# A change to a kernel

A Trainium2 kernel in raw Bass. Each change is traced through the code before it is run; then its result is given, and at the end why.

## The inputs

From the reference program:

~~~python
D_MODEL = 1024
BATCH = 1
SEQ = 512
DEPTH = 2
CHUNK = 64
HEAD_DIM = 64
ATT_HEADS = 6
ATT_WIDTH = ATT_HEADS * HEAD_DIM
ATT_LEFT_CHUNKS = 8
ATT_BAND = (ATT_LEFT_CHUNKS + 1) * CHUNK
REL_CLIP = 128
CONV_WIDTH = D_MODEL // 4
CONV_KERNEL = 31
RET_HEADS = 6
RET_WIDTH = RET_HEADS * HEAD_DIM
D_MIX = ATT_WIDTH + CONV_WIDTH + RET_WIDTH
D_IN = 3 * ATT_WIDTH + 2 * CONV_WIDTH + 4 * RET_WIDTH
SPLITS = (ATT_WIDTH, 2 * ATT_WIDTH, 3 * ATT_WIDTH,
          3 * ATT_WIDTH + 2 * CONV_WIDTH,
          3 * ATT_WIDTH + 2 * CONV_WIDTH + RET_WIDTH,
          3 * ATT_WIDTH + 2 * CONV_WIDTH + 2 * RET_WIDTH,
          3 * ATT_WIDTH + 2 * CONV_WIDTH + 3 * RET_WIDTH)
D_FF = 4 * D_MODEL
ROPE_BASE = 10000.0
EPS = 1e-6
NEG_INF = -1e30
DEPTH_2 = 1
N_HEADS = 8
V_DIM = 2 * HEAD_DIM
ROPE_THETA = 10000.0
Q_BLOCK = 128
SSM_GROUP = 16
SSM_GROUPS = 32
SSM_WIDTH = SSM_GROUP * SSM_GROUPS
SSM_STATE = 64
DT_MIN = 0.001
DT_MAX = 0.1
D_FF_2 = 2816
CONV_WIDTH_2 = 3
def setup_inputs(seed=0):
    out = dict(first_inputs(seed))
    for name, value in second_inputs(seed + 1).items():
        if name != "x":
            out[name + "_2"] = value
    return out
def setup_inputs(seed=0):
    import zlib
    import numpy as np
    out = dict(_drawn_inputs(seed))
    spreads = {}
    factors = {'norm_mlp_pre': 2.988,
     'norm_mlp_post': 3.139,
     'conv_ln_g': 3.327,
     'conv_ln_b': 3.584,
     'norm1_gain_2': 8.0,
     'q_norm_gain_2': 8.0,
     'k_norm_gain_2': 8.0,
     'lambda_q1_2': 8.0,
     'lambda_k1_2': 8.0,
     'lambda_q2_2': 64.0,
     'lambda_k2_2': 64.0,
     'subln_gain_2': 28.855,
     'ssm_a_re_2': 64.0,
     'ssm_a_im_2': 64.0,
     'ssm_log_dt_2': 64.0,
     'ssm_b_re_2': 64.0,
     'ssm_b_im_2': 64.0,
     'ssm_c_re_2': 64.0,
     'ssm_c_im_2': 64.0,
     'b_glu_2': 36.384,
     'norm2_gain_2': 7.668,
     'conv_b_2': 7.76}
    for name, (base, spread) in spreads.items():
        noise = np.random.default_rng([zlib.crc32(name.encode()), seed]).standard_normal(out[name].shape)
        drawn = base * np.exp(spread * noise) if base else spread * noise
        out[name] = __import__('jax').numpy.asarray(drawn.astype(out[name].dtype))
    for name, factor in factors.items():
        out[name] = (out[name] * factor).astype(out[name].dtype)
    return out
~~~

## The kernel

This version passes the check below. Parts that the changes do not touch are left out, as marked.

~~~python
from contextlib import ExitStack
import numpy as np
import concourse.bass as bass
from concourse import mybir
ALU = mybir.AluOpType
ACT = mybir.ActivationFunctionType
AX_X = mybir.AxisListType.X
F32 = mybir.dt.float32
F32R = mybir.dt.float32r
P = 128
T = 512
NT = T // P
D = 1024
KD = D // P
EPS = 1e-6
DEPTH = 2
HD = 64
# ... lines 18 to 21 left out
CB = CW // P
# ... lines 23 to 26 left out
KU = UNIT // GROUP
# ... lines 28 to 35 left out
MASKED = 8e30
# ... lines 37 to 41 left out
LC = dict(g_mlp=0, g_next=KD, g_mix_post=2 * KD, g_mlp_post=3 * KD, conv_w=4 * KD, conv_b=4 * KD + CB * TAPS)
LC["ln_g"] = LC["conv_b"] + CB
LC["ln_b"] = LC["ln_g"] + CB
N_LC = LC["ln_b"] + CB
SC, _n = {}, 0
for _name, _w in (("g0", KD), ("g2", KD), ("qg", 1), ("kg", 1), ("subln", 1), ("a_re", NS), ("a_im", NS),
                  ("log_dt", NS), ("d", 4), ("b_glu", 4), ("conv", N_UP2 * 16)):
    SC[_name] = _n
# ... lines 50 to 62 left out
SUB = 4
N_SUB = T // SUB
# ... lines 65 to 70 left out
    act_step=8, free0=2, free1=2, free2=2, free3=2, free4=4, free5=4, free6=4, free7=4, full0=2,
    full1=2, full2=2, full3=2, full4=4, full5=4, full6=4, full7=4, h_hi=8, h_lo=8, half_done=2,
    split_ready=8, w_loaded0=64, w_loaded1=64)
PER_PASS_2 = dict(
    dve_step=8, free0=2, free1=2, free2=2, free3=2, free4=4, free5=4, free6=4, free7=4, full0=2,
    full1=2, full2=2, full3=2, full4=4, full5=4, full6=4, full7=4, h32=4, h_hi=4, h_lo=4, half_done=2,
    silu2=4, split_ready=6, tap0=8, up_scaled=8, w_loaded0=96, w_loaded1=96)
PER_LAYER = dict(
# ... lines 79 to 81 left out
    full7=20, gate_sig=2, h_hi=32, h_lo=32, half_done=18, in_scaled=3, layer_loaded=16, normed=5,
# ... lines 83 to 87 left out
    def at(self, name):
        return self.base.get(name, 0) + self.n.get(name, 0)
    def up(self, name, k=1):
        self.n[name] = self.n.get(name, 0) + k
        return self.at(name)
# ... lines 93 to 132 left out
        m.bank = [ctx.enter_context(nc.psum_tensor(f"bank{i}", [P, T], F32)) for i in range(8)]
# ... lines 134 to 152 left out
SEMAPHORES = [
# ... lines 154 to 190 left out
    "pool_step",
    "skip_added",
    "gate_ready",
    "probs_turned", "att_turned",
# ... lines 195 to 201 stand in the diff
    "added",
    "result_ready",
] + [f"full{i}" for i in range(8)] + [f"free{i}" for i in range(8)]
class Memory:
    pass
def memory(nc):
    top = [nc.sbuf_base]
    def put(name, shape, dt=F32, at=None):
        size = 4 * int(np.prod(shape[1:]))
        if at is None:
            at = (top[0] + 63) // 64 * 64
            top[0] = at + size
        assert at + size <= nc.sbuf_usable_end, (name, at + size, nc.sbuf_usable_end)
        return nc.alloc_sbuf_tensor_at(name, shape, dt, offset=at)
# ... lines 216 to 218 left out
    m.act_hi = put("act_hi", [P, KD, T], F32R)
    m.act_lo = put("act_lo", [P, KD, T], F32R)
    m.raw = [put(f"raw{i}", [P, UNIT]) for i in range(2)]
    m.w_hi = [put(f"w_hi{i}", [P, UNIT], F32R) for i in range(2)]
    m.w_lo = [put(f"w_lo{i}", [P, UNIT], F32R) for i in range(2)]
    m.cmat = put("cmat", [P, 5, P])
    m.ident, m.avg256, m.blk64, m.avg128, m.rot = (m.cmat[:, i, :] for i in range(5))
# ... lines 226 to 231 stand in the diff
    m.small = put("small", [P, 40])
    m.tmul = put("tmul", [P, TURN_A + TURN_B])
    m.std, m.rstd_post, m.rstd = m.small[:, 0:4], m.small[:, 4:8], m.small[:, 8:12]
    m.nmax, m.rowsum, m.rcp = m.small[:, 12:16], m.small[:, 16:20], m.small[:, 20:24]
    m.lam = m.small[:, 24:32]
    m.eps_col = m.small[:, 32:36]
    m.par = put("par", [P, N_PAR, NS])
    m.rrow = put("rrow", [P, T])
    m.sin_t, m.cos_t = (put(f"turn_table{i}", [P, NS, TURN_A + TURN_B]) for i in range(2))
    top[0] = (top[0] + 63) // 64 * 64
# ... lines 242 to 245 left out
    def ar(name, shape, kb, dt=F32):
        return put(name, shape, dt, at=arena + int(kb * 1024))
# ... lines 248 to 268 left out
    m.q2 = ar("q2", [P, KD, T], 0)
    m.k2 = ar("k2", [P, KD, T], 16)
# ... lines 271 to 280 left out
    m.ctab = [put("ctab0", [P, SUB, NS, 32], at=late_at - 8192), ar("ctab1", [P, SUB, NS, 32], 84)]
    m.ctab_end = [ar(f"ctab_end{i}", [P, NS, 32], 32 + 2 * i) for i in range(2)]
    m.taps = ar("taps", [P, SUB, 4, P], 76)
    m.w = [put(f"w{i}", [P, T], at=x_at + 2048 * i) for i in range(3)]
    m.state = [put(f"state{i}", [P, 4, N_SUB], at=x_at + 2048 * (3 + i)) for i in range(2)]
# ... lines 286 to 293 stand in the diff
    m.gates = ar("gates", [P, KD, T], 56)
    m.v2 = put("v2", [P, NT, D], at=x_at)
    m.s_hi, m.s_lo = (ar(f"sum{i}", [P, 4, T], 72 + 8 * i, F32R) for i in range(2))
    m.att = [ar(f"att{i}", [P, T], 32 + 2 * i) for i in range(4)] + [ar(f"att{4 + i}", [P, T], 88 + 2 * i) for i in range(3)] + [m.cos]
    m.pt2 = [put("pt2_0", [P, T], at=late_at), m.sin]
    m.o_root, m.o_square = (put(name, [P, T], at=late_at + 2048 * (1 + i)) for i, name in enumerate(("o_root", "o_square")))
    m.mask = put("mask", [P, T], at=late_at + 2048 * 3)
    return m
def loads(sp, a, m, s, out):
# ... lines 303 to 306 left out
    sp.dma_start(m.scol[:], a["scol"]).then_inc(s["const_loaded"], 16)
    beside = []
    def load(*parts):
# ... lines 310 to 312 left out
        for to, of in parts:
            sp.dma_start(to(m.raw[slot]), of).then_inc(s[f"w_loaded{slot}"], 16)
# ... lines 315 to 323 left out
    def layer(l):
        def bias_table(h):
            sp.dma_start(m.bias_table[bass.ds(l, 1), h].rearrange("a (p r) -> p (a r)", p=P),
                         a["bias_row"][bass.ds(l, 1), h].to_broadcast([P, N_BIAS])).then_inc(s["table_made"], 16)
# ... lines 328 to 345 left out
        def up(g, _):
            column_group(a["w_up"], l, g * GROUP)
# ... lines 348 to 357 left out
    for to, of in ((m.b_pow[:, 0], a["bmat"]), (m.braw[:], a["braw"]), (m.rope[:], a["rope2"]),
                   (m.lam4[:].rearrange("p r d -> p (r d)"), a["lam4"].to_broadcast([P, 4 * HD]))):
        sp.dma_start(to, of).then_inc(s["table_loaded"], 16)
# ... lines 361 to 375 left out
    def up(g, _):
        for r in range(0, D, KU * P):
            load(*[(into(KU, GROUP, i * G2, G2), rows(a["w_up_2"], 0, r, KU, g * G2 + i * D_FF_2, G2)) for i in range(2)])
# ... lines 379 to 385 left out
def low_parts(pool, m, s):
# ... lines 387 to 427 left out
    def link(ins):
        ins.then_inc(s["pool_step"], 1)
        pool.wait_ge(s["pool_step"], c.up("pool_step"))
# ... lines 431 to 497 left out
    def turns(b):
        shape = [P, 4, TURN_A, TURN_B]
        wide = lambda x: x[:].rearrange("p (s a b) -> p s a b", s=4, a=TURN_A)
        sin, cos, both = wide(m.sin_n[b % 2]), wide(m.cos_n[b % 2]), wide(m.both)
        of = slice(4 * b, 4 * b + 4)
# ... lines 503 to 542 left out
def products(pe, m, s):
    c = Counts()
    bank = m.bank
# ... lines 546 to 550 left out
    def fill(b):
        pe.wait_ge(s[f"free{b}"], c.up(f"free{b}"))
# ... lines 553 to 559 left out
    def accumulate(b, o, pairs, first, last, end):
# ... lines 561 to 563 left out
        for n, ((lh, ll, rh, rl), i) in enumerate(steps):
            mm = pe.matmul(o, ll if i == 2 else lh, rl if i == 1 else rh,
# ... lines 566 to 600 left out
    def mean_columns(b):
# ... lines 602 to 604 left out
        for t in range(NT):
            for part, x in enumerate((m.sums, m.squares[(KD - 1) % 4])):
                mm = pe.matmul(bank[b][:, t:t + 1], x[:, t * P:(t + 1) * P], m.per_d, start=(part == 0), stop=(part == 1))
        mm.then_inc(s[f"full{b}"], 1)
    def spread_rows(b, column):
# ... lines 610 to 612 left out
        for t in range(NT):
            mm = pe.matmul(bank[b][:, t * P:(t + 1) * P], column[:, t:t + 1].to_broadcast([P, P]), m.ident, start=True, stop=True)
# ... lines 615 to 625 left out
    def first_group(pieces=False):
        for b in range(4):
            fill(b)
        for k in range(KD):
# ... lines 630 to 639 left out
            for b in range(4):
# ... lines 641 to 645 left out
                for i in range(3):
                    mm = pe.matmul(bank[b][:], (wl if i == 2 else wh)[:, k % KU, cols], (m.act_lo if i == 1 else m.act_hi)[:, k, :],
# ... lines 648 to 652 left out
    def one(b, lhsT, rhs, o=None):
        fill(b)
        pe.matmul(bank[b][:] if o is None else o, lhsT, rhs, start=True, stop=True).then_inc(s[f"full{b}"], 1)
    def head(h):
        return slice(HD * (h % 2), HD * (h % 2) + HD)
    def rotate(n):
        src, b = (m.rqT, n) if n < B3 else (m.rkT, n - B3)
        one(TURN_BANK, m.rot, src[:, b, :])
    def retention():
        for i in range(RETENTION_STEPS):
            if LAG <= i < PAIR_STEPS + LAG:
# ... lines 664 to 668 left out
                for comp in range(2):
                    h = 2 * p + comp
                    mm = pe.matmul(bank[b][head(h), j * P:T], m.rv[:, j, h * HD:(h + 1) * HD], m.pr[:, 2 * (i % 2) + comp, 0:T - j * P],
# ... lines 672 to 685 left out
    def attention(i):
        if turned(i):
# ... lines 688 to 693 left out
            for kc in range(t + 1):
                mm = pe.transpose(bank[6][:, kc * P:(kc + 1) * P], m.pr[:, 2 * (step % 2) + comp, kc * P:(kc + 1) * P], m.ident)
            mm.then_inc(s["full6"], 1)
        if valued(i) is not None:
# ... lines 698 to 702 left out
            for kc in range(t + 1):
                for comp in range(2):
                    h = 2 * p + comp
                    mm = pe.matmul(bank[7][head(h), t * P:(t + 1) * P], m.v[:, kc, h * HD:(h + 1) * HD],
# ... lines 707 to 724 left out
    def conv_norm(i):
        for stage in CONV_NORM.get(i, ()):
            if stage in (MEAN, VARIANCE):
# ... lines 728 to 730 left out
                for k in range(CB):
                    mm = pe.matmul(bank[CONV_BANK][:], m.avg256, m.conv[:, k, :] if stage == MEAN else m.sig[:, k, :],
# ... lines 733 to 767 left out
        def up(g, i):
            if isinstance(g, int) and g == 0:
                first_group()
            else:
                feature_major(4)
# ... lines 773 to 787 left out
    def spread():
# ... lines 789 to 791 left out
        for blk in range(4):
            for q in range(4):
                for part, row in ((0, POW_RE), (1, POW_IM)):
                    mm = pe.matmul(bank[4 + part][strips[q], blk * P:(blk + 1) * P],
                                   m.par[:, row, 4 * blk + q:4 * blk + q + 1].to_broadcast([P, 32]), m.ident, start=True, stop=True)
                    if blk == 3 and q == 3:
                        mm.then_inc(s[f"full{4 + part}"], 1)
    def short_response():
        fill(6)
        pe.wait_ge(s["ctab_made"], 1)
        for blk in range(4):
            for part, table in enumerate(m.ctab):
                for q in range(4):
                    i = 4 * blk + q
                    mm = pe.matmul(bank[6][strips[q], blk * P:(blk + 1) * P], m.braw[:, part, i, :], table[:, 0:SUB, i, :],
                                   start=(part == 0), stop=(part == 1))
        mm.then_inc(s["full6"], 1)
    def sums_in(blk):
# ... lines 810 to 814 left out
        for r in range(4):
            for j in range(SUB):
                for part in range(2):
                    q = (r + part) % 4
                    mm = pe.matmul(bank[4 + part][:, q * P:(q + 1) * P], m.b_pow[strips[q], SUB - 1 - j, part, blk, :],
                                   m.uT[strips[q], blk, j * N_SUB:(j + 1) * N_SUB], start=(j == 0), stop=(j == SUB - 1))
                    if j == SUB - 1:
                        mm.then_inc(s["strip_done" if r < 3 else f"full{4 + part}"], 1)
            if r < 3:
                pe.wait_ge(s["strip_done"], c.up("strip_done", 2))
    def sums_out(blk):
# ... lines 826 to 833 left out
        for j in range(SUB):
            for part in range(2):
                table = m.ctab[part][:, j + 1] if j < SUB - 1 else m.ctab_end[part][:]
                for q in range(4):
# ... lines 838 to 853 stand in the diff
        for blk in range(4):
            if p == SUMS_IN_AT[blk]:
# ... lines 856 to 864 stand in the diff
    for t in range(NT):
        mm = pe.matmul(bank[7][:, t * P:(t + 1) * P], m.eps_col[:, t:t + 1].to_broadcast([P, P]), m.ident, start=True, stop=True)
    mm.then_inc(s["full7"], 1)
# ... lines 868 to 879 left out
    def gate_piece(n):
        blk, half = gate_part(n)
# ... lines 882 to 888 left out
    pe.wait_ge(s["q_ready"], c.up("q_ready", 2 * KD))
    n_steps = N_HEADS * NT
    for i in range(ATT_STEPS):
        if i < n_steps:
            h, t = divmod(i, NT)
            for comp in range(2):
                half = slice(HD * comp, HD * comp + HD)
                one(4 + comp, m.q2[half, h, t * P:(t + 1) * P], m.k2[half, h, 0:(t + 1) * P], bank[4 + comp][:, 0:(t + 1) * P])
        if 3 <= i < n_steps + 3:
# ... lines 898 to 901 left out
            for kc in range(t + 1):
                mm = pe.transpose(bank[to][:, kc * P:(kc + 1) * P], m.att[(i - 3) % 4][:, kc * P:(kc + 1) * P], m.ident)
            mm.then_inc(s[f"full{to}"], 1)
# ... lines 905 to 907 left out
        if 4 <= i < n_steps + 4:
# ... lines 909 to 912 left out
            for kc in range(t + 1):
                mm = pe.matmul(bank[7][:, t * P:(t + 1) * P], m.v2[:, kc, h * P:(h + 1) * P],
                               m.pt2[(i - 4) % 2][:, kc * P:(kc + 1) * P], start=(kc == 0), stop=(kc == t))
            if t == NT - 1:
                mm.then_inc(s["full7"], 1)
# ... lines 918 to 923 left out
    def up(g, i):
        if isinstance(g, int) and g == 0:
            first_group()
        else:
            feature_major(4)
# ... lines 929 to 936 left out
TURN_BANKS, O_MEAN = (6, 3), 2
ATT_STEPS = N_HEADS * NT + 6
GATE_STEPS = [*range(27), 28, 29, 30, 32, 33]
def gate_part(n):
    unit, part = divmod(n, 4)
    within, half = divmod(part, 2) if n < 28 else (part % 2, part // 2)
# ... lines 943 to 971 left out
MEAN, CENTER, VARIANCE, ROOT, SCALE, SPLIT = range(6)
# ... lines 973 to 976 left out
CONV_BANK = 3
# ... lines 978 to 982 left out
def norm_steps(i):
    return [(stage, item) for item, begin in enumerate(NORM_BEGINS, 1) for stage, after in enumerate(NORM_STAGES)
            if begin + after + (LATE if stage == SPLIT and item < B3 else 0) == i]
def norm_tiles(m, item):
    x = m.qT if item == 2 else m.kT
# ... lines 988 to 1000 stand in the diff
SUMS_IN_AT, SUMS_OUT_AT = (8, 12, 16, 20), (14, 18, 22, 26)
STATES_AT = ((9, 10, 11), (13, 14, 15), (17, 18, 19), (21, 22, 23))
GELU_AT = 32
# ... lines 1004 to 1011 left out
def functions(act, a, m, s):
# ... lines 1013 to 1019 left out
    bank = m.bank
# ... lines 1021 to 1023 left out
    def use(*banks):
        for b in banks:
            c.up(f"full{b}")
            c.up(f"free{b}")
    def full(b):
        use(b)
        act.wait_ge(s[f"full{b}"], c.at(f"full{b}"))
    def freed(b):
        act.wait_ge(s[f"free{b}"], c.at(f"free{b}"))
    def link(ins, name="act_step"):
        ins.then_inc(s[name], 1)
        act.wait_ge(s[name], c.up(name))
    def hi(done=None, n=UNIT, dmas=1):
# ... lines 1037 to 1043 left out
        act.activation(m.w_hi[slot][:, 0:n], m.raw[slot][:, 0:n], ACT.Copy).then_inc(s["w_hi"], 1)
    def evac(b, to, func=ACT.Copy, n=T, **kw):
        full(b)
        act.activation(to, bank[b][:, 0:n], func, **kw).then_inc(s[f"free{b}"], 1)
    def inverse_root(b, y, yy, eps=m.eps):
        full(b)
        link(act.activation(y, bank[b][:], ACT.Ln, bias=eps))
        link(act.activation(y, y, ACT.Exp, scale=-0.5))
        act.activation(yy, y, ACT.Square).then_inc(s["rough_root"], 1)
    def square(n, x):
        if n >= 4:
            act.wait_ge(s["squares_added"], c.at("squares_added") + max(1, n - 4))
        act.activation(m.squares[n % 4][:], x, ACT.Square).then_inc(s["squares_made"], 1)
        if n == KD - 1:
            c.up("squares_added", KD - 2)
    def root(b):
        full(b)
        act.activation(m.std, bank[b][:, 0:NT], ACT.Sqrt, bias=m.eps).then_inc(s[f"free{b}"], 1)
# ... lines 1062 to 1064 left out
    def rates():
        par = m.par
        act.activation(par[:, DT, :], m.scol[:, SC["log_dt"]:SC["log_dt"] + NS], ACT.Exp).then_inc(s["param_act"], 1)
        act.wait_ge(s["param_dve"], N_PARAM_MAG)
        act.activation(par[:, MAG, :], par[:, RATE, :], ACT.Exp).then_inc(s["param_act"], 1)
    def directions():
        par = m.par
        act.wait_ge(s["param_dve"], N_PARAM_ARG)
        act.activation(par[:, SIN, :], par[:, SIN_ARG, :], ACT.Sin, scale=-TWO_PI).then_inc(s["param_act"], 1)
# ... lines 1074 to 1084 left out
    def pre_norm(gain, of, done=None, dmas=1, last=5):
# ... lines 1086 to 1125 left out
    def copy_hi(to, of, name="act_hi", **kw):
# ... lines 1127 to 1206 left out
    def gain(name, cols=m.lcol, at=LC):
        return lambda k: cols[:, at[name] + k:at[name] + k + 1]
    def layer(l):
# ... lines 1210 to 1237 left out
        for g in range(D // GROUP):
# ... lines 1239 to 1241 left out
            for b in range(4):
# ... lines 1243 to 1249 left out
                act.activation(m.f[:, k, :], bank[b][:], ACT.Copy).then_inc(s[f"free{b}"], 1)
        pre_norm(gain("g_mlp"), new)
        def up(g, i):
            use(0, 1, 2, 3)
            if isinstance(g, int) and g == 0:
                act.wait_ge(s["full3"], c.at("full3"))
                hi()
            else:
                hi("half")
            for b in range(4):
                freed(b)
                link(act.activation(m.hid[:, b, :], m.hid[:, b, :], ACT.Square))
                act.activation(m.h_hi[i][:, b, :], m.hid[:, b, :], ACT.Copy).then_inc(s["h_hi"], 1)
            if isinstance(g, int) and g == 0:
                for half in range(2):
                    act.activation(m.f[:, 4 * half:4 * half + 4, :].rearrange("p k t -> p (k t)"),
                                   m.eps.to_broadcast([P, 4 * T]), ACT.Copy, scale=0.0).then_inc(s["f_clear"], 1)
# ... lines 1267 to 1291 left out
    hi()
    full(7)
    act.activation(m.e_mean[0:HD, :], m.avg128[0:HD, :], ACT.Copy, scale=2.0 / HD)
    act.activation(m.e_parts[0:HD, :], bank[7][0:HD, :], ACT.Copy).then_inc(s["eps_row"], 1)
# ... lines 1296 to 1316 stand in the diff
        for q in range(4):
            strip = slice(32 * q, 32 * q + 32)
            ins = act.activation(m.taps[strip, :, :, strip].rearrange("p d b c -> p b d c"),
                                 bank[6][strip, :].rearrange("p (b d c) -> p b d c", b=4, d=SUB), ACT.Copy)
            ins.then_inc(s["kernel_made"], 1)
        act.wait_ge(s["kernel_made"], 4)
        act.sem_inc(s["free6"], 1)
    for p in range(32):
        if p and p % 4 == 0:
            hi("half" if p // 4 % 2 else None)
        if p == 2:
            act.wait_ge(s["lam_ready"], 1)
            act.activation(m.lam[:, 2:4], m.lam[:, 0:2], ACT.Exp).then_inc(s["lam_exp"], 1)
# ... lines 1330 to 1347 stand in the diff
    for p in range(V2_AT[0], PROJ_AT + 9):
        if p in SUMS_OUT_AT:
            use(6)
# ... lines 1351 to 1370 left out
                act.wait_ge(s["glu_ready"], c.up("glu_ready"))
                copy_hi(in_chunks(m.g_hi[:, b, :]), in_time(m.uT[:, b, :]), "h_hi")
        if p > PROJ_AT:
            at = p - PROJ_AT - 1
# ... lines 1375 to 1382 stand in the diff
        freed(1)
        for b in range(4):
            gate = m.gates[:, 4 * g + b, :] if g < 2 else m.gate[:, b, :]
            act.activation(gate, gate, ACT.Sigmoid).then_inc(s["gate_ready"], 1)
    n_steps = N_HEADS * NT
    for i in range(ATT_STEPS):
# ... lines 1389 to 1403 left out
        if 3 <= i < n_steps + 3:
            n = ((i - 3) % NT + 1) * P
            of = TURN_BANKS[i % 2]
            full(of)
            link(act.activation(m.pt2[(i - 3) % 2][:, 0:n], bank[of][:, 0:n], ACT.Copy), "probs_turned")
            act.sem_inc(s[f"free{of}"], 1)
# ... lines 1410 to 1412 left out
        if 4 <= i < n_steps + 4 and (i - 4) % NT == NT - 1:
# ... lines 1414 to 1417 left out
            act.activation(m.o_square[:], bank[7][:], ACT.Square).then_inc(s["o_squared"], 1)
            act.activation(m.q2[:, h, :], bank[7][:], ACT.Copy).then_inc(s["free7"], 1)
# ... lines 1420 to 1444 left out
    for k in range(KD):
# ... lines 1446 to 1449 left out
        if k == 3:
            act.wait_ge(s["full7"], c.at("full7"))
# ... lines 1452 to 1456 left out
    def up(g, i):
        if not isinstance(g, int) or g:
            hi(7, dmas=2)
            hi("half", dmas=2)
            act.wait_ge(s["h_lo"], c.at("h_lo"))
        for b in range(4):
            full(b)
            if b == 3 and (not isinstance(g, int) or g):
                hi(dmas=2)
            act.wait_ge(s["up_scaled"], c.up("up_scaled"))
            act.activation(m.hid[:, b, :], bank[b][:], ACT.Identity, scale=column(g, b, 2), bias=column(g, b, 3)
                           ).then_inc(s["tap0"], 1)
        for b in range(2):
            freed(b)
            act.activation(m.hid[:, b, :], m.hid[:, b, :], ACT.Silu).then_inc(s["silu2"], 1)
        for b in range(2):
            act.wait_ge(s["h32"], c.up("h32"))
            copy_hi(m.h_hi[i][:, b, :], m.hid2[:, b, :], "h_hi")
        c.up("h_lo", 2)
# ... lines 1476 to 1479 left out
def arithmetic(dve, m, s):
    c = Counts()
    bank = m.bank
    for i in range(8):
        c.up(f"free{i}")
    def use(*banks):
        for b in banks:
            c.up(f"full{b}")
            c.up(f"free{b}")
    def full(b):
        use(b)
        dve.wait_ge(s[f"full{b}"], c.at(f"full{b}"))
    def freed(b):
        dve.wait_ge(s[f"free{b}"], c.at(f"free{b}"))
    def link(ins, name="dve_step"):
        ins.then_inc(s[name], 1)
        dve.wait_ge(s[name], c.up(name))
    def wait(name, k=1):
        dve.wait_ge(s[name], c.up(name, k))
# ... lines 1499 to 1510 left out
    def post_norm(post_gain, pre_gain):
        inverse(MEAN_POST, m.rstd_post)
        full(ROOT_POST)
        def scale(k):
# ... lines 1515 to 1539 left out
    def gain(name, cols=m.lcol, at=LC):
# ... lines 1541 to 1605 left out
    def refine(b, y, yy, eps=m.eps):
        wait("rough_root")
        dve.scalar_tensor_tensor(yy, bank[b][:], eps, yy, ALU.add, ALU.mult).then_inc(s[f"free{b}"], 1)
        freed(b)
        link(dve.scalar_tensor_tensor(y, yy, 3.0, y, ALU.subtract, ALU.mult))
# ... lines 1611 to 1614 left out
    def layer_norm(i):
        for stage, item in norm_steps(i):
# ... lines 1617 to 1621 left out
            if stage == SCALE:
                use(b_var)
                rstd, rough = norm_tiles(m, item)
# ... lines 1625 to 1631 left out
    def conv_norm(i):
        for stage in CONV_NORM.get(i, ()):
# ... lines 1634 to 1639 left out
            if stage == SCALE:
                use(CONV_BANK)
                rstd = m.ypad[:, 0, 0:T]
# ... lines 1643 to 1649 left out
    def at(name):
        assert c.at("param_dve") == name, (c.at("param_dve"), name)
# ... lines 1652 to 1692 left out
    def powers():
# ... lines 1694 to 1697 left out
        power = [(par[:, POW_RE + k, :], par[:, POW_IM + k, :]) for k in range(SUB)]
# ... lines 1699 to 1720 left out
    def layer(l):
# ... lines 1722 to 1736 left out
        wait("bias_loaded", 6 * 16)
        link(dve.tensor_scalar(m.btab[:], m.btab[:], -8.0, None, ALU.mult))
        link(dve.memset(m.btab[0:HD, :, T - HD:T], MASKED), "table_scaled")
        wait("rope_loaded", 16)
# ... lines 1741 to 1750 left out
        wait("decay_loaded", 3 * 16)
# ... lines 1752 to 1756 left out
        def up(g, i):
            if not isinstance(g, int) or g:
                dve.wait_ge(s["h_lo"], c.at("h_lo"))
            for b in range(4):
                full(b)
                dve.scalar_tensor_tensor(m.hid[:, b, :], bank[b][:], 0.0, m.rrow[:], ALU.max, ALU.mult).then_inc(s[f"free{b}"], 1)
            for b in range(4):
                freed(b)
                if isinstance(g, int) and g == 0 and b == 3:
                    wait("f_clear", 2)
                low(m.h_lo[i][:, b, :], m.hid[:, b, :], m.h_hi[i][:, b, :], "h_hi", "h_lo")
        def down(g, i):
            for half in range(2):
                for b in range(4):
# ... lines 1771 to 1773 left out
                    dve.tensor_tensor(sums, sums, bank[4 + b][:], ALU.add).then_inc(s[f"free{4 + b}"], 1)
                    if isinstance(g, int) and g == N_UP - 1:
                        freed(4 + b)
                        dve.sem_inc(s["f_done"], 1)
        mlp_order(dve, c, up, down, N_UP, PER_PASS)
        post_norm(gain("g_mlp_post"), gain("g_next"))
        dve.sem_inc(s["arena_free"], 1)
# ... lines 1781 to 1789 left out
    dve.sem_inc(s["arena_free"], 1)
    layers(dve, c, layer)
    dve.scalar_tensor_tensor(m.eps_col, m.std, P * EPS, m.std, ALU.mult, ALU.mult).then_inc(s["eps_row"], 1)
    par = m.par
    for b in range(4):
        full(b)
        dve.tensor_tensor(m.uT[:, b, :].rearrange("p (j n) -> p j n", j=SUB), in_order(bank[b][:]), in_order(m.rrow[:]),
                          ALU.mult).then_inc(s[f"free{b}"], 1)
        freed(b)
        dve.sem_inc(s["u_ready"], 1)
    use(7)
    lo_rows = slice(HD // 2, HD)
    dve.wait_ge(s["eps_row"], 2)
    dve.tensor_tensor(m.e_parts[lo_rows, :], bank[7][lo_rows, :], m.e_parts[lo_rows, :].bitcast(F32), ALU.subtract).then_inc(s["free7"], 1)
# ... lines 1804 to 1809 stand in the diff
        if i:
            ins.then_inc(s["lam_ready"], 1)
# ... lines 1812 to 1818 stand in the diff
    part = m.b_part[:]
    for k in range(SUB - 1):
        step(dve.tensor_tensor(flat(k + 1, 0), flat(k, 0), bank[4][:], ALU.mult))
        step(dve.tensor_tensor(part, flat(k, 1), bank[5][:], ALU.mult))
        step(dve.tensor_tensor(flat(k + 1, 0), flat(k + 1, 0), part, ALU.subtract))
# ... lines 1824 to 1827 left out
    dve.sem_inc(s["free4"], 1)
    dve.sem_inc(s["free5"], 1)
# ... lines 1830 to 1833 left out
    def states(blk, stage):
        w0, w1, w2 = (x[:] for x in m.w)
        sin, cos = m.sin_n[blk % 2][:], m.cos_n[blk % 2][:]
        if stage == 0:
# ... lines 1838 to 1840 left out
            dve.tensor_tensor(w0, bank[4][:], cos, ALU.mult).then_inc(s["dve_step"], 1)
            dve.tensor_tensor(w2, bank[4][:], sin, ALU.mult).then_inc(s["free4"], 1)
# ... lines 1843 to 1845 left out
            dve.tensor_tensor(w1, bank[5][:], cos, ALU.mult).then_inc(s["free5"], 1)
# ... lines 1847 to 1856 left out
        if stage == 2:
            z0, z1, z2, sin, cos = (x.rearrange("p (q n) -> p q n", q=4)[:, :, 0:N_SUB - 1] for x in (w0, w1, w2, sin, cos))
# ... lines 1859 to 1861 left out
            dve.tensor_tensor(xr, xr, z2, ALU.subtract).then_inc(s["state_ready"], 1)
            dve.tensor_tensor(xi, z0, sin, ALU.mult)
            wait("state_ready")
            link(dve.tensor_tensor(z2, z1, cos, ALU.mult))
            link(dve.tensor_tensor(xi, xi, z2, ALU.add), "state_ready")
    def skip(q):
        full(6)
        dve.scalar_tensor_tensor(m.uT[:, q, :], m.uT[:, q, :], m.scol[:, SC["d"] + q:SC["d"] + q + 1], bank[6][:],
# ... lines 1870 to 1894 stand in the diff
        if p == SHORT_AT:
            use(6)
        if p - 1 in SUMS_OUT_AT:
# ... lines 1898 to 1905 stand in the diff
        if p == GELU_AT + 2:
            for b in range(4):
                low(in_chunks(m.h_lo[0][:, b, :]), in_time(m.uT[:, b, :]), in_chunks(m.h_hi[0][:, b, :]), "h_hi", "h_lo")
# ... lines 1909 to 1911 left out
        if p == GLU_AT + 4:
            for b, of in enumerate(GLU_BANKS):
                use(of)
                freed(of)
                g = in_time(m.uT[:, b, :])
                dve.tensor_tensor(g, g, in_chunks(m.gate[:, b, :]), ALU.mult).then_inc(s["glu_ready"], 1)
            for b in range(4):
                low(in_chunks(m.g_lo[:, b, :]), in_time(m.uT[:, b, :]), in_chunks(m.g_hi[:, b, :]), "h_hi", "h_lo")
            dve.wait_ge(s["h_lo"], c.at("h_lo"))
# ... lines 1921 to 1928 stand in the diff
    link(dve.tensor_scalar(m.lam[:, 4:5], m.lam[:, 4:5], LAM_INIT, -1.0, ALU.add, ALU.mult))
    n_steps = N_HEADS * NT
    c.up("gate_ready", 8)
    def gate_ssm(k):
        wait("gate_ready")
        link(dve.tensor_tensor(m.ssm[:, k, :], m.ssm[:, k, :], m.gate[:, k % 4, :], ALU.mult))
# ... lines 1935 to 1944 stand in the diff
                gate_ssm(blk - 12)
            full(blk % 2)
            gate = m.gates[:, blk, :] if blk < 8 else m.gate[:, blk % 4, :]
            dve.tensor_tensor(gate, bank[blk % 2][:], m.rrow[:], ALU.mult).then_inc(s[f"free{blk % 2}"], 1)
        if 1 <= i <= n_steps:
            n = ((i - 1) % NT + 1) * P
            k = 2 * ((i - 1) % 2)
            wait("probs", 2)
# ... lines 1953 to 1970 left out
    for g in range(2):
        for b in range(4):
# ... lines 1973 to 1975 left out
            dve.tensor_tensor(total, total, bank[b][:], ALU.mult).then_inc(s[f"free{b}"], 1)
# ... lines 1977 to 1982 left out
    def add_to_x(b, k):
        freed(b)
        full(b)
        dve.tensor_tensor(m.x[:, k, :], m.x[:, k, :], bank[b][:], ALU.add).then_inc(s[f"free{b}"], 1)
# ... lines 1987 to 1990 left out
    def split_bank(k):
        wait("x_kept")
        split(k, bank[k][:], gain("g2", m.scol, SC))
        dve.wait_ge(s["act_lo"], c.at("act_lo"))
        dve.sem_inc(s[f"free{k}"], 1)
# ... lines 1996 to 2004 left out
    def up(g, i):
        def scale(b):
            full(b)
            dve.tensor_tensor(bank[b][:], bank[b][:], m.rrow[:], ALU.mult).then_inc(s["up_scaled"], 1)
        def taps(b):
            wait("tap0")
            link(dve.scalar_tensor_tensor(m.hid[:, b, 1:T], bank[b][:, 0:T - 1], column(g, b, 1), m.hid[:, b, 1:T], ALU.mult, ALU.add))
            dve.scalar_tensor_tensor(m.hid[:, b, 2:T], bank[b][:, 0:T - 2], column(g, b, 0), m.hid[:, b, 2:T], ALU.mult, ALU.add
                                     ).then_inc(s[f"free{b}"], 1)
        before = not isinstance(g, int) or g
        scale(0)
        for b in range(1, 4):
            scale(b)
            taps(b - 1)
        if before:
            add_to_x(4, 0)
        taps(3)
        if before:
            add_to_x(5, 1)
        for b in range(2):
            wait("silu2")
            freed(2 + b)
            dve.tensor_tensor(m.hid2[:, b, :], m.hid[:, b, :], m.hid[:, 2 + b, :], ALU.mult).then_inc(s["h32"], 1)
            if before:
                add_to_x(6 + b, 2 + b)
        for b in range(2):
            c.up("h32")
            low(m.h_lo[i][:, b, :], m.hid2[:, b, :], m.h_hi[i][:, b, :], "h_hi", "h_lo")
        if before:
            for b in range(4):
                add_to_x(4 + b, 4 + b)
    def down(g, i):
        if isinstance(g, int) and g == N_UP2 - 1:
            for k in range(KD):
                add_to_x(4 + k % 4, k)
                dve.sem_inc(s["result_ready"], 1)
    mlp_order(dve, c, up, down, N_UP2, PER_PASS_2)
def constants():
    f = np.float32
    eye = np.eye(P, dtype=f)
    rot = np.zeros((P, P), f)
# ... lines 2046 to 2050 left out
    blk = np.kron(np.eye(P // HD), np.full((HD, HD), 1.0 / HD))
    cmat = np.stack([eye, np.full((P, P), 1.0 / CW), blk, np.full((P, P), 1.0 / P), rot], 1).astype(f)
    pos = np.arange(T, dtype=f)
    half = HD // 2
    def table(inv):
        ang = (pos[None, :] * inv.astype(f)[:, None]).astype(f).astype(np.float64)
        full = np.tile(ang, (P // half, 1))
# ... lines 2058 to 2063 stand in the diff
    mask = np.where(np.arange(T)[None, :] - (T - P) > np.arange(P)[:, None], MASKED, 0.0)
    kcol = np.tile(np.array([[EPS, HALF_PI, 1.0 / D]]), (P, 1))
    return dict(cmat=cmat, rope1=rope1, rope2=rope2, decay=decay.astype(f), mask=mask.astype(f), kcol=kcol.astype(f),
                tmul=np.tile((SUB * np.concatenate([np.arange(TURN_A) * TURN_B, np.arange(TURN_B)]))[None, :], (P, 1)).astype(f))
def layout(i):
# ... lines 2069 to 2086 left out
    out["scol"] = np.concatenate([cols(g["norm_mix_pre"][0], KD), cols(g["norm2_gain_2"][0], KD),
                                  np.tile(g["q_norm_gain_2"][0], 2)[:, None], np.tile(g["k_norm_gain_2"][0], 2)[:, None],
# ... lines 2089 to 2116 left out
~~~

## The check

Each version is built for the chip and then run in the instruction-level simulator with its race detector on. The run must end, and the outputs must be finite and agree with the reference within bounds. A version can fail by a data race, a semaphore race, a deadlock, NaN or inf, wrong values, a read of memory that it has not written, or a refusal by the build. The simulator fills memory that was never written with NaN and refuses most reads of bytes that still belong to an earlier tile.

## Change 1, to the kernel above

~~~diff
--- before.py
+++ after.py
@@ -195,7 +195,7 @@
     "state_ready",
     "gelu",
     "glu_ready",
-    "q_squared", "q_normed", "q_ready",
+    "q_squared", "q_columns", "q_normed", "q_ready", "partner0", "partner1",
     "lam_exp", "lam_ready",
     "o_squared", "o_normed",
     "up_scaled", "tap0", "silu2", "h32",
@@ -226,6 +226,7 @@
     m.rope = put("rope", [P, 2, T])
     m.cos, m.sin = m.rope[:, 0, :], m.rope[:, 1, :]
     m.lcol = put("lcol", [P, N_LC])
+    m.q_scale = put("q_scale", [P, 2, 8, NT], at=top[0] - 4 * N_LC)
     m.scol = put("scol", [P, N_SC])
     m.kcol = put("kcol", [P, 3])
     m.eps, m.half_pi, m.per_d = (m.kcol[:, i:i + 1] for i in range(3))
@@ -286,8 +287,10 @@
     m.both = put("both", [P, T], at=x_at + 2048 * 5)
     m.sin_n, m.cos_n = ([put(f"{name}{i}", [P, T], at=x_at + 2048 * (6 + k) if i == 0 else arena + 1024 * (36 + 2 * k)) for i in range(2)]
                         for k, name in enumerate(("sin_n", "cos_n")))
-    m.q_square = [ar(f"q_square{i}", [P, T], 56 + 2 * i) for i in range(2)]
-    m.q_root = [ar(f"q_root{i}", [P, T], 60 + 2 * i) for i in range(2)]
+    m.q_square = [ar(f"q_square{i}", [P, T], 56 + 2 * i) for i in range(4)]
+    m.partner = [ar(f"partner{i}", [P, T], 68 + 2 * i) for i in range(2)]
+    m.q_root = [ar(f"q_root{i}", [P, T], 72 + 2 * i) for i in range(2)]
+    m.q_mean, m.q_power = (ar(name, [P, 2, 8, NT], 72 + 2 * i) for i, name in enumerate(("q_mean", "q_power")))
     m.g_hi, m.g_lo = (ar(f"gated{i}", [P, 4, T], 76 + 8 * i, F32R) for i in range(2))
     m.uT = put("uT", [P, 4, T], at=late_at)
     m.ssm = ar("ssm", [P, KD, T], 40)
@@ -838,16 +841,21 @@
                     mm = pe.matmul(bank[6][strips[q], j * N_SUB:(j + 1) * N_SUB], table[:, 4 * blk + q, :], m.state[part][:, q, :],
                                    start=False, stop=(part == 1), skip_group_check=True)
         mm.then_inc(s["full6"], 1)
-    def q_mean(j):
+    def q_columns(n):
+        pe.wait_ge(s["q_squared"], c.up("q_squared", 4))
+        fill(7)
+        for j in range(4):
+            for t in range(NT):
+                mm = pe.matmul(bank[7][:, 0:8 * NT].rearrange("p (c j t) -> p c j t", c=2, t=NT)[:, :, j, t], m.q_square[j][:, t * P:(t + 1) * P],
+                               m.blk64.rearrange("p (c d) -> p c d", c=2)[:, :, 0], start=True, stop=True)
+        mm.then_inc(s["full7"], 1)
+    def k_mean(j):
         pe.wait_ge(s["q_squared"], c.up("q_squared"))
         fill(7)
         if j == 0:
             pe.wait_ge(s["eps_row"], 3)
-        pe.matmul(bank[7][:], m.blk64, m.q_square[j % 2][:], start=True, stop=False)
+        pe.matmul(bank[7][:], m.blk64, m.q_square[j % 4][:], start=True, stop=False)
         pe.matmul(bank[7][:], m.e_mean[0:HD, :], m.e_parts[0:HD, :], start=False, stop=True).then_inc(s["full7"], 1)
-    def q_partner(j):
-        pe.wait_ge(s["q_normed"], c.up("q_normed"))
-        one(7, m.rot, m.q_root[j % 2][:])
     def hook(p):
         if p == SHORT_AT:
             short_response()
@@ -856,9 +864,10 @@
                 sums_in(blk)
             if p == SUMS_OUT_AT[blk]:
                 sums_out(blk)
-        for n in q_jobs_at(p):
-            kind, j = q_job(n)
-            (q_mean if kind == "mean" else q_partner)(j)
+        for n in jobs_at(p, COLUMNS_AT):
+            q_columns(n)
+        for j in jobs_at(p, K_AT):
+            k_mean(j)
     spread()
     fill(7)
     pe.wait_ge(s["eps_row"], 1)
@@ -988,13 +997,12 @@
     return x[:, 0, :], x[:, 1, :]
 def norm_banks(item):
     return (4, 5) if item == B3 else (2, 3)
-def q_job(n):
-    order = (("mean", 0), ("mean", 1), ("partner", 0), ("mean", 2), ("partner", 1), ("mean", 3), ("partner", 2), ("partner", 3))
-    kind, b = order[n % 8]
-    return kind, 4 * (n // 8) + b
-Q_JOBS = [12, 14, 16, 18, 20, 22, *range(24, 32), *range(35, 44), *range(48, 57)]
-def q_jobs_at(p):
-    return [Q_JOBS.index(p)] if p in Q_JOBS else []
+COLUMNS_AT, COLUMN_ROOT_AT = (9, 17), 18
+K_AT = (22, 24, 26, 28, 30, 36, 38, 42)
+PARTNER_AT = (6, 7, 10, 10, 14, 15, 18, 18, 21, 22, 24, 26, 29, 34, 36, 40)
+ROTATE_AT = (8, 8, 12, 12, 16, 16, 20, 20)
+def jobs_at(p, at):
+    return [n for n, q in enumerate(at) if q == p]
 V2_AT, GLU_AT, PROJ_AT = (32, 44), 40, 52
 V2_BANKS, GLU_BANKS, PROJ_BANKS = ((0, 1, 2, 3), (1, 2, 3, 0)), (4, 5, 6, 0), (1, 2, 3, 0)
 SHORT_AT = 10
@@ -1296,21 +1304,42 @@
     act.preload_act_table_set(LN_EXP)
     def block_of(j):
         return (m.q2 if j < KD else m.k2)[:, j % KD, :]
-    def q_square(j):
+    def block_out(b, j):
+        full(b)
+        if j >= KD + 4:
+            act.wait_ge(s["q_normed"], j - KD - 3)
+        elif j >= 4:
+            act.wait_ge(s["q_columns"], j // 4)
+        act.activation(m.q_square[j % 4][:], bank[b][:], ACT.Square).then_inc(s["q_squared"], 1)
+        gain = m.lam[:, 6:7] if j < KD else m.scol[:, SC["kg"]:SC["kg"] + 1]
+        act.activation(block_of(j), bank[b][:], ACT.Copy, scale=gain).then_inc(s[f"free{b}"], 1)
+        freed(b)
+    def fetch_partner(j):
         if j >= 2:
-            act.wait_ge(s["q_normed"], j - 1)
-        act.activation(m.q_square[j % 2][:], block_of(j), ACT.Square).then_inc(s["q_squared"], 1)
-    def job(n):
-        kind, j = q_job(n)
-        ahead = {0: 1, 2: 2, 4: 3, 7: 4} if n < 24 else {0: 1, 2: 2, 4: 3}
-        if n % 8 in ahead:
-            q_square(4 * (n // 8) + ahead[n % 8])
-        if kind == "mean":
+            act.wait_ge(s["q_ready"], j - 1)
+        half = HD // 2
+        for r in range(0, P, half):
+            of = r + half if r % HD == 0 else r - half
+            act.dma_start(m.partner[j % 2][r:r + half, :], block_of(j)[of:of + half, :]).then_inc(s[f"partner{j % 2}"], 16)
+    def column_root():
+        root, power = m.q_scale[:], m.q_power[:]
+        act.wait_ge(s["q_columns"], 2)
+        link(act.activation(root, m.q_mean[:], ACT.Ln))
+        link(act.activation(root, root, ACT.Exp, scale=-0.5))
+        act.activation(power, root, ACT.Square).then_inc(s["rough_root"], 1)
+    def jobs(p):
+        for j in jobs_at(p, PARTNER_AT):
+            fetch_partner(j)
+        for n in jobs_at(p, COLUMNS_AT):
+            use(7)
+        if p == COLUMN_ROOT_AT:
+            column_root()
+        for j in jobs_at(p, K_AT):
             if j >= 2:
-                act.wait_ge(s["q_ready"], j - 1)
-            inverse_root(7, m.q_root[j % 2][:], m.q_square[j % 2][:], eps=0.0)
-        else:
-            use(7)
+                act.wait_ge(s["q_ready"], KD + j - 1)
+            else:
+                act.wait_ge(s["q_columns"], 3)
+            inverse_root(7, m.q_root[j % 2][:], m.q_square[j % 4][:], eps=0.0)
     def short_response():
         act.wait_ge(s["taps_clear"], 1)
         full(6)
@@ -1330,18 +1359,14 @@
         if p % 8 >= 4:
             b = p % 4
             g = p // 8
-            evac(b, block_of(4 * g + b), scale=-1.0 if g < 2 else 1.0)
-            freed(b)
-        if p == Q_JOBS[0] - 2:
-            q_square(0)
+            block_out(b, 4 * g + b)
         if p == SHORT_AT:
             short_response()
         if p in SUMS_IN_AT:
             use(4, 5)
         if p in SUMS_OUT_AT:
             use(6)
-        for n in q_jobs_at(p):
-            job(n)
+        jobs(p)
     def v2_out(g, t):
         evac(V2_BANKS[g][t], m.v2[:, t, g * GROUP:(g + 1) * GROUP], scale=m.rstd[:, t:t + 1])
     hi()
@@ -1375,8 +1400,7 @@
             evac(PROJ_BANKS[at % 4], m.ssm[:, at, :])
             if at == 3:
                 hi()
-        for n in q_jobs_at(p):
-            job(n)
+        jobs(p)
     act.wait_ge(s["q_ready"], 2 * KD)
     def gate_sigmoid(g):
         freed(0)
@@ -1804,6 +1828,7 @@
     freed(7)
     dve.sem_inc(s["eps_row"], 1)
     dve.wait_ge(s["table_loaded"], 4 * 16)
+    link(dve.tensor_scalar(m.lam[:, 6:7], m.scol[:, SC["qg"]:SC["qg"] + 1], -1.0, None, ALU.mult))
     for i in range(2):
         ins = dve.tensor_tensor_reduce(m.lam4[:, 2 * i, :], m.lam4[:, 2 * i, :], m.lam4[:, 2 * i + 1, :], 1.0, 0.0,
                                        ALU.mult, ALU.add, m.lam[:, i:i + 1])
@@ -1812,7 +1837,6 @@
         else:
             link(ins)
     link(dve.tensor_scalar(m.lam[:, 5:6], m.scol[:, SC["subln"]:SC["subln"] + 1], -0.5 * (1.0 - LAM_INIT), None, ALU.mult))
-    link(dve.tensor_scalar(m.lam[:, 6:8], m.scol[:, SC["qg"]:SC["kg"] + 1], -0.5, None, ALU.mult))
     full(4)
     full(5)
     flat = lambda k, part: m.b_pow[:, k, part].rearrange("p b n -> p (b n)")
@@ -1870,25 +1894,43 @@
                                  ALU.mult, ALU.add).then_inc(s["free6"], 1)
         freed(6)
         dve.sem_inc(s["skip_added"], 1)
-    def q_norm(j):
+    def q_columns(n):
+        full(7)
+        eps = m.eps_col.rearrange("p (j t) -> p j t", j=1).to_broadcast([P, 8, NT])
+        mean = bank[7][:, 0:8 * NT].rearrange("p (j t) -> p j t", t=NT)
+        dve.scalar_tensor_tensor(m.q_mean[:, n], eps, 1.0 / P, mean, ALU.mult, ALU.add).then_inc(s["free7"], 1)
+        freed(7)
+        dve.sem_inc(s["q_columns"], 1)
+        c.up("q_columns")
+    def column_root():
+        root, power = m.q_scale[:], m.q_power[:]
+        wait("rough_root")
+        link(dve.tensor_tensor(power, power, m.q_mean[:], ALU.mult))
+        link(dve.scalar_tensor_tensor(root, power, 3.0, root, ALU.subtract, ALU.mult))
+        link(dve.tensor_scalar(root, root, -0.5 * 0.125, None, ALU.mult), "q_columns")
+    def rotate(j):
+        x, partner = (m.q2 if j < KD else m.k2)[:, j % KD, :], m.partner[j % 2][:]
+        wait(f"partner{j % 2}", 4 * 16)
+        dve.tensor_tensor(partner, partner, m.sin, ALU.mult).then_inc(s["dve_step"], 1)
+        c.up("dve_step")
+        link(dve.tensor_tensor(x, x, m.cos, ALU.mult))
+        link(dve.tensor_tensor(x, x, partner, ALU.add), "q_ready" if j < KD else "dve_step")
+    def k_norm(j):
+        root, x = m.q_root[j % 2][:], m.k2[:, j, :]
         use(7)
-        rstd = m.q_root[j % 2][:]
-        refine(7, rstd, m.q_square[j % 2][:], eps=0.0)
-        half_gain = m.lam[:, 6:7] if j < KD else m.lam[:, 7:8]
-        dve.scalar_tensor_tensor(rstd, (m.q2 if j < KD else m.k2)[:, j % KD, :], half_gain, rstd,
-                                 ALU.mult, ALU.mult).then_inc(s["q_normed"], 1)
-        c.up("q_normed")
-    def q_rotate(j):
-        q, qn = (m.q2 if j < KD else m.k2)[:, j % KD, :], m.q_root[j % 2][:]
-        full(7)
-        dve.wait_ge(s["q_normed"], c.at("q_normed"))
-        dve.tensor_tensor(q, bank[7][:], m.sin, ALU.mult).then_inc(s["free7"], 1)
-        link(dve.tensor_tensor(qn, qn, m.cos, ALU.mult))
-        freed(7)
-        link(dve.tensor_tensor(q, q, qn, ALU.add), "q_ready")
-    def job(n):
-        kind, j = q_job(n)
-        (q_norm if kind == "mean" else q_rotate)(j)
+        refine(7, root, m.q_square[j % 4][:], eps=0.0)
+        dve.sem_inc(s["q_normed"], 1)
+        link(dve.scalar_tensor_tensor(x, x, -0.5, root, ALU.mult, ALU.mult), "q_ready")
+    def jobs(p):
+        for j in jobs_at(p, ROTATE_AT):
+            rotate(j)
+        for n in jobs_at(p, COLUMNS_AT):
+            q_columns(n)
+        if p == COLUMN_ROOT_AT + 2:
+            column_root()
+        for j in jobs_at(p, K_AT):
+            rotate(KD + j)
+            k_norm(j)
     for p in range(32):
         if p % 8 >= 4:
             use(p % 4)
@@ -1898,8 +1940,7 @@
             skip(SUMS_OUT_AT.index(p - 1))
         for block, stage in state_step(p):
             states(block, stage)
-        for n in q_jobs_at(p):
-            job(n)
+        jobs(p)
     for p in range(V2_AT[0], PROJ_AT + 8):
         if p - 1 in SUMS_OUT_AT:
             skip(SUMS_OUT_AT.index(p - 1))
@@ -1921,8 +1962,7 @@
             dve.sem_inc(s["glu_done"], 1)
         if p >= PROJ_AT:
             use(PROJ_BANKS[(p - PROJ_AT) % 4])
-        for n in q_jobs_at(p):
-            job(n)
+        jobs(p)
     wait("table_loaded", 5 * 16)
     dve.wait_ge(s["lam_exp"], 1)
     link(dve.tensor_tensor(m.lam[:, 4:5], m.lam[:, 2:3], m.lam[:, 3:4], ALU.subtract))
@@ -1935,10 +1975,12 @@
     for i in range(ATT_STEPS):
         if i < n_steps:
             n = (i % NT + 1) * P
+            h = i // NT
             for comp in range(2):
                 at_ = 2 * (i % 2) + comp
                 full(4 + comp)
-                dve.tensor_tensor_reduce(m.att[4 * comp + i % 4][:, 0:n], bank[4 + comp][:, 0:n], m.mask[:, T - n:T], 0.125, 3.0e38,
+                dve.tensor_tensor_reduce(m.att[4 * comp + i % 4][:, 0:n], bank[4 + comp][:, 0:n], m.mask[:, T - n:T],
+                                         m.q_scale[:, h // 4, 4 * comp + h % 4, i % NT:i % NT + 1], 3.0e38,
                                          ALU.add, ALU.min, m.nmax[:, at_:at_ + 1]).then_inc(s[f"free{4 + comp}"], 1)
         for blk in gates_done(i):
             if blk >= 12:
@@ -2058,6 +2100,7 @@
         return np.stack([np.cos(full), np.sin(full)], 1).astype(f)
     rope1 = table((f(1.0) / (f(10000.0) ** np.linspace(0.0, 1.0, half, dtype=f))))
     rope2 = table((f(1.0) / (f(10000.0) ** (np.arange(0, HD, 2, dtype=f) / f(HD)))))
+    rope2[np.arange(P) % HD < half, 1] *= f(-1.0)
     log_g = np.log1p(-(2.0 ** (-5.0 - np.arange(6))))
     diff = np.arange(T)[None, :] - np.arange(P)[:, None]
     decay = np.where(diff[:, None, :] >= 0, np.exp(np.maximum(diff, 0)[:, None, :] * log_g[None, :, None]), 0.0) * HD ** -0.5
~~~

### Trace

1. The hunks in diff order.
   - Semaphores `q_columns`, `partner0` and `partner1` are added.
   - `q_scale` is placed over `lcol`.
   - `q_square` grows to four slots (arena 56-64 KiB), `partner` takes 68-72, `q_root` moves to 72-76, and `q_mean`/`q_power` sit at 72 and 74.
   - PE: `q_columns` and `k_mean` on bank 7 replace `q_mean` and `q_partner`.
   - The `*_AT` schedules replace `Q_JOBS`.
   - ACT: `block_out`, `fetch_partner` (DMA), `column_root` and `jobs`.
   - DVE: `lam[:, 6:7] = -qg` is written and the old `lam[:, 6:8]` write is removed. `q_columns`, `column_root`, `rotate` and `k_norm` are added.
   - The attention score reduce takes a `q_scale` column.
   - The sine rows of `rope2` for each first half are negated.

2. Placement. `q_scale` is 2*8*4*4 = 256 bytes. `N_LC` is 32+62+2+2+2 = 100 words, or 400 bytes, with CB = 2. `at=top[0] - 4 * N_LC` is the start of `lcol`, and an explicit `at` leaves `top` alone. The printed readers of `lcol` are gains inside `layer`. The first write to `q_scale` is ACT's Ln, after `act.wait_ge(s["q_columns"], 2)`, which DVE raises after its layers. That closes for ACT and DVE.

3. Arena 68-76 KiB. The printed neighbours include `taps` at 76-84, `ctab1` at 84-92, `ssm` at 40-56, and `gates` at 56-72, written in attention after the jobs. `s_hi` at 72 is also used late. Whether `braw`, `b_part`, `e_parts`, `gate` or `h_hi` touches 68-76, or 56-64 from p=4, lies in lines left out. The gap left at 64-68 is consistent with a tensor kept there. This stays open without a finding.

4. Does ACT read `lam[:, 6:7]` unordered at p=4? DVE writes it with `link`, so it is complete, and afterwards issues the product with `then_inc(s["lam_ready"], 1)`. ACT has `if p == 2: act.wait_ge(s["lam_ready"], 1)`. Since p=2 comes before p=4, this closes. An AP scale with Copy already stands in `v2_out`.

5. Slots of `q_square`. Blocks 0..3 leave at p=4..7, 4..7 at 12..15, 8..11 at 20..23 and 12..15 at 28..31.
   - PE `q_columns(0)` at p=9 waits for `q_squared` 4, and the second at 17 waits for 8.
   - `k_mean(0)` at 22 waits for 9 (block 8, p=20). `k_mean(4)` at 30 waits for 13 (block 12, p=28). `k_mean(7)` at 42 waits for 16.
   - Block 4 waits for `q_columns` 1 (DVE p=9) and block 8 for 2 (DVE p=17).
   - Block 12 waits for `q_normed` 1 (K at 22) and block 15 at p=31 for 4 (K at 28).
   
   Each overwrite follows the last reader. `q_normed` is raised after `refine` has waited on its link.

6. Bank 7 shape. The output `(c j t)` with c=2, t=4 gives j=4, and `[:, :, j, t]` is [P,2] with stride 16 floats. lhsT is `q_square[j][:, t*P:(t+1)*P]`, so tokens land on output partitions. rhs is columns 0 and 64 of `blk64`, each holding 1/64 on its own half. Does each `start=True` spoil earlier columns? The Trainium skill's PSUM page says that the flag clears bits of the bank, not data. Every group here is one matmul, so no later addition depends on the bits. DVE reads after `full7`, and the PE completes matmuls in order.

7. `q_mean[:, n]` is [P,8,4] with index 4*c+j. The read is `m.q_scale[:, h // 4, 4 * comp + h % 4, t]`, the same index. `eps_col` holds P*EPS*std^2, and times 1/P it is EPS*std^2, as an unnormalised projection needs. It is covered by `dve.wait_ge(s["eps_row"], 2)`.

8. Column root. ACT makes y by Ln and Exp, linked, then power = y^2 and `rough_root`. DVE computes (y^2 m - 3)y = -2y', times -0.0625, giving 0.125y'. ACT issues this at p=18 and DVE takes it at p=20. The first K root is at 22, so the order of `rough_root` counts agrees. `q_columns` reaches 3, with DVE's counter at 2 before the link. `q_root` 0 and 1 overlay `q_mean` and `q_power`, and K jobs 0 and 1 wait for `q_columns` 3.

9. Partner DMAs. Four DMAs of 32 partitions each add 16, and DVE waits for 64 more per use of the slot. The DMA page warns that an intermediate count proves nothing, but this wait is for the full sum, and the slot's next batch is issued only after its consumption. The source is complete because `freed(b)` follows the copy. Fetches at 6,7,10,10,14,15,18,18 follow blocks at 4..7 and 12..15. Fetches at 21,22,24,26,29,34,36,40 follow blocks at 20..23 and 28..31.

10. Reuse of `partner[j % 2]`.
    - j=2 waits for `q_ready` 1, after `rotate(0)` at DVE p=8.
    - j=8 waits for 7, after `rotate(6)` at p=20.
    - j=10 at p=24 waits for 9, which comes only from `k_norm(0)` at p=22, and that follows `rotate(8)`.
    - j=15 at 40 waits for 14, from `k_norm(5)` at 36.
    
    Each fetch is no later than its rotate (21 ≤ 22 up to 40 ≤ 42). No cycle appears.

11. DVE chain in `rotate`. Partner times sin raises `dve_step` and counts it. The linked x times cos then waits for both, and the sum is linked. x is overwritten only after the DMAs that read it have landed. Totals: `q_ready` 8+8 = 16, equal to `2 * KD`.

12. K root slots. j=2 waits for `q_ready` 9, that is `k_norm(0)`. ACT's Square over `q_square` in `inverse_root` follows `full7`, after PE's read. Bank 7 counts: ACT does `use(7)` at 9 and 17 and `full(7)` at the K jobs; DVE uses 7 at the same places, in the same order.

13. Signs. q2 = -qg*q, and k2 = kg*k with -0.5*(-2y') = y'. The score is negative as before, and the reduce takes min. Each y is constant over a head half, so it commutes with the rotation. Partner rows swap the halves, and the first-half sine is negated: x1 cos - x2 sin, x2 cos + x1 sin. The `rot` lines are left out, but this is the standard half rotation. `MASKED` 8e30 times a positive scale near 0.125y' stays huge and finite.

14. Is a [P,1] scale legal in `tensor_tensor_reduce`? The Vector page allows an fp32 pointer scalar, with an immediate beside it. Whether this builder method takes one as its scale is not printed. The write to `q_scale` was linked before attention.

15. Weighing. No traced wait fails. The riskiest new access is the DMA into a reused `partner` slot, closed by `act.wait_ge(s["q_ready"], j - 1)`. What remains open is unseen arena tenants in 56-76 KiB and the pointer scale. The forecast is that the version passes.

Verdict before the run: it passes the check (chance of passing: 75 in 100).

### Result

The version passed the check. It also gave the right result on a Trainium2 chip.

## Why change 1 passed

A near version failed with a data race:

~~~text
RaceCondition: Single-core race (core 0)
WRITE(q_root0_132) without proper synchronization with prior op READ(q_mean_134) which is DVE instruction #1004, but this WRITE is only synchronized with DVE instructions through #1003.
Prior Instruction I-13343 : DVE TensorTensor wait:S[rough_root]>=9 out=[dt.float32@q_power_135_set:[[64, 128], [1, 64]]] in=[dt.float32@q_power_135_set:[[64, 128], [1, 64]], dt.float32@q_mean_134_set:[[64, 128], [1, 64]]] op=AluOpType.mult  update:S[dve_step]++1
[cut]
~~~

From that version to this one:

~~~diff
--- before.py
+++ after.py
@@ -1338,4 +1338,6 @@
             if j >= 2:
                 act.wait_ge(s["q_ready"], KD + j - 1)
+            else:
+                act.wait_ge(s["q_columns"], 3)
             inverse_root(7, m.q_root[j % 2][:], m.q_square[j % 4][:], eps=0.0)
     def short_response():
@@ -1900,4 +1902,5 @@
         freed(7)
         dve.sem_inc(s["q_columns"], 1)
+        c.up("q_columns")
     def column_root():
         root, power = m.q_scale[:], m.q_power[:]
@@ -1905,5 +1908,5 @@
         link(dve.tensor_tensor(power, power, m.q_mean[:], ALU.mult))
         link(dve.scalar_tensor_tensor(root, power, 3.0, root, ALU.subtract, ALU.mult))
-        link(dve.tensor_scalar(root, root, -0.5 * 0.125, None, ALU.mult))
+        link(dve.tensor_scalar(root, root, -0.5 * 0.125, None, ALU.mult), "q_columns")
     def rotate(j):
         x, partner = (m.q2 if j < KD else m.k2)[:, j % KD, :], m.partner[j % 2][:]
~~~

The tightest place is the overlay: `q_root` and the pair `q_mean`, `q_power` both start at arena 72 KiB. ACT's `inverse_root(7, m.q_root[j % 2][:], ...)` for the first two K blocks overwrites what DVE's `column_root` reads. For the first block `full7` does not order this: the PE's `k_mean(0)` waits for `q_squared`, a free bank and `eps_row`, none of them raised by the column-root chain. For the second block it does, since `k_mean(1)` waits for the `free7` that DVE's `refine` of the first block raises after `column_root`.

The line that holds is `act.wait_ge(s["q_columns"], 3)`. Its third increment comes from the last link of `column_root`, on the `tensor_scalar` of `root`. Two increments come earlier from `dve.sem_inc(s["q_columns"], 1)`. The added `c.up("q_columns")` makes DVE's own link wait for 3. DVE links each step, so at 3 the product that reads `q_mean` and `power` has completed.

The near version lacks that wait and ends in a plain `dve_step` link. Its message names exactly this pair: a write of `q_root0` against the read of `q_mean` by the DVE multiply of `q_power`, instruction #1004, with the writer synchronised only through #1003. The rule, from the message, is that the writer must be ordered after that read; the overlay itself comes from the code.

The trace in hindsight. The forecast was right. Step 8 decided it: it named the overlay of `q_root` on `q_mean` and `q_power` and the wait for `q_columns` 3. Step 15 ranked the reused `partner` slot as riskiest; the near version's run shows that the step 8 wait was the one that mattered. Steps 3 and 14 rested on left-out lines or unprinted builder behaviour: arena tenants in 56-76 KiB, and a pointer scale in `tensor_tensor_reduce`. The pass in the simulator and the right result on the chip settle both for this kernel.

To carry over. When a change lays a later phase's scratch over an earlier phase's buffers, check that the first write of each reused slot is ordered, by a wait or an explicit drain, after the earlier buffers' last reads and writes have completed, on whichever engine makes it; a bank handshake whose producers do not depend on those accesses does not cover it.
